# A change to a kernel

A Trainium2 kernel in Tile for eight cores. Each change is traced through the code before it is run; then its result is given, and at the end why.

## The inputs

From the reference program:

~~~python
D_MODEL = 1024
BATCH = 1
SEQ = 1024
DEPTH = 1
D_MIX = D_MODEL
D_CONV = D_MIX // 2
N_CONV_HEADS = 8
CONV_WIDTH = 31
D_POOL = D_MIX - D_CONV
POOL_WINDOWS = (2, 4, 8, 16)
N_POOL_GROUPS = len(POOL_WINDOWS)
POOL_GROUP_DIM = D_POOL // N_POOL_GROUPS
D_IN = 2 * D_CONV + D_POOL
D_FF = 2816
FFN_CONV_WIDTH = 3
EPS = 1e-6
kernel_name = "hybrid_conformer_pool_convffn_block"
_drawn_inputs = setup_float32
def setup_float32(seed: int = 0) -> dict:
    key = jax.random.key(0)
    ks = jax.random.split(key, 17)
    f32 = jnp.float32
    L = DEPTH
    def nrm(k, shape, scale):
        return jax.random.normal(k, shape, f32) * scale
    return {
        "x": jax.random.normal(ks[0], (BATCH, SEQ, D_MODEL), f32),
        "norm_mix_g": 1.0 + nrm(ks[1], (L, D_MODEL), 0.05),
        "w_in": nrm(ks[2], (L, D_MODEL, D_IN), D_MODEL ** -0.5),
        "conv_a_w": nrm(ks[3], (L, CONV_WIDTH, D_CONV), CONV_WIDTH ** -0.5),
        "conv_a_b": nrm(ks[4], (L, D_CONV), 0.02),
        "ln_a_g": 1.0 + nrm(ks[5], (L, D_CONV), 0.05),
        "ln_a_b": nrm(ks[6], (L, D_CONV), 0.02),
        "pool_w": nrm(ks[7], (L, N_POOL_GROUPS, POOL_GROUP_DIM, POOL_GROUP_DIM), POOL_GROUP_DIM ** -0.5),
        "pool_scale": 1.0 + nrm(ks[8], (L, D_POOL), 0.1),
        "w_out": nrm(ks[9], (L, D_MIX, D_MODEL), D_MIX ** -0.5),
        "norm_ffn_g": 1.0 + nrm(ks[10], (L, D_MODEL), 0.05),
        "w_up": nrm(ks[11], (L, D_MODEL, 2 * D_FF), D_MODEL ** -0.5),
        "conv_f_w": nrm(ks[12], (L, FFN_CONV_WIDTH, D_FF), FFN_CONV_WIDTH ** -0.5),
        "conv_f_b": nrm(ks[13], (L, D_FF), 0.02),
        "w_down": nrm(ks[14], (L, D_FF, D_MODEL), D_FF ** -0.5),
        "norm_final_g": 1.0 + nrm(ks[15], (D_MODEL,), 0.05),
    }
def setup_float32(seed=0):
    import zlib
    import numpy as np
    out = dict(_drawn_inputs(seed))
    spreads = {}
    factors = {'conv_a_b': 3.925, 'ln_a_b': 7.258, 'conv_f_b': 6.64}
    for name, (base, spread) in spreads.items():
        noise = np.random.default_rng([zlib.crc32(name.encode()), seed]).standard_normal(out[name].shape)
        drawn = base * np.exp(spread * noise) if base else spread * noise
        out[name] = __import__('jax').numpy.asarray(drawn.astype(out[name].dtype))
    for name, factor in factors.items():
        out[name] = (out[name] * factor).astype(out[name].dtype)
    return out
def setup_inputs():
    return {k: jnp.asarray(v).astype(jnp.bfloat16) for k, v in setup_float32(0).items()}
~~~

## The kernel

This version passes the check below. Parts that the changes do not touch are left out, as marked.

~~~python
import ml_dtypes
import numpy as np
from concourse import mybir, bass
from concourse.masks import make_identity
from concourse.replica_groups import get_cc_xor_peer_info
BF = mybir.dt.bfloat16
F32 = mybir.dt.float32
ACT = mybir.ActivationFunctionType
ALU = mybir.AluOpType
ET = mybir.EngineType
EPS = 1e-6
WINDOWS = (2, 4, 8, 16)
FFH = 1408
NT = 11
TABW = 2 * 288
# ... lines 16 to 25 left out
def _table():
    t = np.zeros((8, 128, TABW), np.float32)
    for r in range(8):
        first = r < 2
        for gs in range(2):
            w = WINDOWS[2 * (r % 2) + gs]
            base = 288 * gs
            for o in range(-2, 256):
# ... lines 34 to 36 left out
                for s in range(o - w + 1, o + 1):
# ... lines 38 to 43 left out
                    elif s < 128:
# ... lines 45 to 49 left out
def _masks():
    t = np.ones((8, 128, 2), np.float32)
    t[0:2, :, 0] = 0.0
    t[0, :, 1] = 0.0
    return t.reshape(8 * 128, 2)
def kernel(tc, ins, outs):
    nc = tc.nc
    PE = nc.tensor
    V = nc.vector
    A = nc.scalar
    G = nc.gpsimd
    SP = nc.sync
    tab_d = nc.inline_tensor(_table(), name="postab")
    msk_d = nc.inline_tensor(_masks(), name="posmask")
    with (
        tc.tile_pool(name="sb", bufs=1) as sb,
        tc.tile_pool(name="ps", bufs=1, space=bass.MemoryType.PSUM) as ps,
        tc.manual_schedule(engines={ET.PE, ET.DVE, ET.Activation, ET.Pool, ET.SP}),
    ):
        def bank(i, shape, dt=F32, name=None):
            return ps.tile(shape, dt, tag=f"b{i}", name=name or f"bk{i}")
        def peer(arm, x):
            p = get_cc_xor_peer_info(arm.logical, x, node_id_4=arm.node_id_4)
            return dict(pid=p.peer_pid, routing_id=p.peer_routing_id, dma_engine_mask=p.peer_dma_mask)
        def rows(nm):
            return ins[nm][0].rearrange("(k p) -> k p", p=128)
        def after(dma, inst):
            tc.add_manual_dep(dma.ins, inst.ins.name, mybir.DependencyInfo(mybir.DependencyClass.Sync, mybir.DependencyReason.DATA), reason="load pacing")
        def mm(out, lhsT, rhs, start, stop):
            return PE.matmul(out, lhsT, rhs, start=start, stop=stop, skip_group_check=True)
        def scaled(eng, out, in_, col):
            if eng is A:
                return A.activation(out, in_, ACT.Copy, scale=col)
            return eng.tensor_scalar(out=out, in0=in_, scalar1=col, scalar2=None, op0=ALU.mult)
        ident = sb.tile([128, 128], BF, name="ident")
        make_identity(nc, ident[:])
        vt0 = sb.tile([8, 128], BF, name="vt0")
        vt1 = sb.tile([64, 128], BF, name="vt1")
        vt2 = sb.tile([62, 128], BF, name="vt2")
        A.dma_start(out=vt0[:], in_=rows("norm_mix_g"))
        A.dma_start(out=vt2[:], in_=ins["conv_a_w"][0].rearrange("k (c p) -> (k c) p", p=128))
        A.preload_act_table_set("silu_and_others")
        small = [(0, "norm_ffn_g", 8), (8, "conv_a_b", 2), (10, "pool_scale", 2), (12, "ln_a_g", 4), (16, "ln_a_b", 4), (20, "conv_f_b", 11)]
        for r0, nm, n in small:
            G.dma_start(out=vt1[r0:r0 + n, :], in_=rows(nm))
        G.dma_start(out=vt1[31:64, :], in_=ins["conv_f_w"][0].rearrange("k (c p) -> (k c) p", p=128))
        pid = SP.partition_id()
        xp = sb.tile([128, 2, 1024], BF, name="xp")
        xh = sb.tile([32, 1024], BF, name="xh")
        SP.dma_start(out=xp[:, 0, :], in_=ins["x"][0, bass.ds((pid // 2) * 256, 128), :])
        SP.dma_start(out=xp[:, 1, :], in_=ins["x"][0, bass.ds((pid // 2) * 256 + 128, 128), :])
        SP.dma_start(out=xh[:], in_=ins["x"][0, bass.ds((((pid // 2) + 3) % 4) * 256 + 224, 32), :])
        xhq = sb.tile([128, 256], BF, name="xhq")
        SP.dma_start(out=xhq[:], in_=ins["x"][0, bass.ds((((pid // 2) + 3) % 4) * 256 + 224, 32), :].rearrange("t (q c) -> (t q) c", q=4))
        tabm = sb.tile([128, 2], F32, name="tabm")
        w_in = sb.tile([128, 8, 3, 256], BF, name="w_in", tag="wbig")
        wi = ins["w_in"][0].rearrange("(k p) n -> p k n", p=128)
        hs = pid % 2
        for j, c in ((0, 512), (1, 0), (2, 1024)):
            for k in (0, 4):
                SP.dma_start(out=w_in[:, k:k + 4, j, :], in_=wi[:, k:k + 4, bass.ds(hs * 256 + c, 256)])
            if j == 0:
                SP.dma_start(out=tabm[:], in_=msk_d[bass.ds(pid * 128, 128), :])
        tab = sb.tile([128, TABW], BF, name="tab")
        SP.dma_start(out=tab[:], in_=tab_d[bass.ds(pid * 128, 128), :])
        pw = sb.tile([128, 2, 128], BF, name="pw")
        SP.dma_start(out=pw[:], in_=ins["pool_w"][0].rearrange("g c d -> c g d"))
        xo = sb.tile([128, 1024], BF, name="xo")
        xo2 = sb.tile([2, 1024], BF, name="xo2")
        SP.dma_start(out=xo[:], in_=ins["x"][0, bass.ds(pid * 128, 128), :])
        SP.dma_start(out=xo2[:], in_=ins["x"][0, bass.ds(((pid + 7) % 8) * 128 + 126, 2), :])
        w_out = sb.tile([128, 8, 1024], BF, name="w_out", tag="wout")
        wo = ins["w_out"][0].rearrange("(k p) n -> p k n", p=128)
        SP.dma_start(out=w_out[:, 4:6, :], in_=wo[:, bass.ds(hs * 2 + 4, 2), :])
        SP.dma_start(out=w_out[:, 6:8, :], in_=wo[:, bass.ds(6 - hs * 2, 2), :])
        SP.dma_start(out=w_out[:, 0:2, :], in_=wo[:, bass.ds(hs * 2, 2), :])
        SP.dma_start(out=w_out[:, 2:4, :], in_=wo[:, bass.ds(2 - hs * 2, 2), :])
        half = pid // 4
        wu = ins["w_up"][0].rearrange("(k p) n -> p k n", p=128)
        wg = sb.tile([128, 8, FFH], BF, name="wg")
# ... lines 130 to 136 stand in the diff
                if only is None or q == only:
# ... lines 138 to 145 stand in the diff
        vp = V.partition_id()
        hv, hgv = vp % 2, vp // 4
        ha = A.partition_id() % 2
        o512 = sb.tile([128, 128], BF, name="o512")
        V.memset(o512[:], 1.0 / 512)
        o1024 = sb.tile([128, 1], BF, name="o1024")
        V.memset(o1024[:], 1.0 / 1024)
        onesf = sb.tile([128, 128], F32, name="onesf")
        V.memset(onesf[:], 1.0)
        mhalf = sb.tile([128, 3], F32, name="mhalf")
        V.memset(mhalf[:], -0.5)
        Wp = sb.tile([128, 4, 2, 8], F32, name="Wp")
        V.memset(Wp[:], 0.0)
        R = sb.tile([128, 4, 2, 288], BF, name="R")
        for s in range(1, 4):
            V.memset(R[32 * s:32 * s + 32, :, :, 0:8 * s], 0.0)
        eye4 = sb.tile([128, 32], BF, name="eye4")
        for s in range(4):
            V.tensor_copy(eye4[32 * s:32 * s + 32, :], ident[32 * s:32 * s + 32, 32 * s:32 * s + 32])
        T4 = sb.tile([128, 4, 32], F32, name="T4")
        E4 = sb.tile([128, 32], F32, name="E4")
        V.tensor_reduce(out=E4[:], in_=ident[:].rearrange("p (t q) -> p t q", q=4), axis=mybir.AxisListType.X, op=ALU.add)
        V.tensor_copy(T4[:], E4[:].unsqueeze(1).broadcast_to([128, 4, 32]))
        x1z = sb.tile([128, 8, 2, 128], BF, name="x1z")
        V.memset(x1z[:], 0.0)
        yr = sb.tile([128, 4, 130], BF, name="yr")
# ... lines 172 to 181 stand in the diff
                for _ in range(n):
                    PE.matmul(t[:], wz[:, 0:128], wz[:], start=True, stop=True)
            warm(7, 4, "warm0")
            gmp = bank(4, [128, 8], BF, "gmp")
            PE.transpose(gmp[:], vt0[:], ident[0:8, 0:8])
            warm(6, 1, "warm0b")
            gm = sb.tile([128, 8], F32, name="gm")
            V.tensor_copy(gm[:], gmp[:])
            wps = bank(3, [128, 4, 62], F32, "wps")
            for s in range(4):
                for j in range(4):
                    mm(wps[32 * s:32 * s + 32, j, :], vt2[:, 32 * j:32 * j + 32], ident[0:62, 0:62], j == 0, True)
            for s in range(4):
                q0 = 1 if s == 3 else 0
                k0 = 23 - 8 * s + q0
                A.activation(Wp[32 * s:32 * s + 32, :, :, q0:8].rearrange("p j c q -> p j q c"),
                             wps[32 * s:32 * s + 32, :, 2 * k0:2 * (k0 + 8 - q0)].rearrange("p j (q c) -> p j q c", c=2), ACT.Copy, scale=0.5)
            S = sb.tile([128, 4, 16, 32], BF, name="S")
            def build(j):
                G.tensor_tensor(
                    out=S[:, j, :, :], in0=eye4[:].unsqueeze(1).broadcast_to([128, 16, 32]),
                    in1=Wp[:, j, :, :].rearrange("p c q -> p (c q)").unsqueeze(2).broadcast_to([128, 16, 32]), op=ALU.mult)
            warm(7, 1, "warm1")
            pt = [bank(i, [128, 3, 288], BF, f"pt{i}") for i in range(3)]
            for c0, cn, src in ((32, 128, xp[:, 0, :]), (160, 128, xp[:, 1, :]), (0, 32, xh[:])):
                for k in range(8):
                    PE.transpose(pt[k // 3][:, k % 3, c0:c0 + cn], src[:, k * 128:k * 128 + 128], ident[0:cn, 0:cn])
            warm(7, 1, "warm2")
            junk = sb.tile([128, 1024], BF, name="junk")
            ss = sb.tile([128, 3], F32, name="ss")
            for b in range(2):
                A.activation(junk[:], xp[:, b, :], ACT.Square, scale=1.0 / 32, accum_out=ss[:, b:b + 1])
            ssq = sb.tile([128, 1], F32, name="ssq")
            A.activation(junk[:, 0:256], xhq[:], ACT.Square, scale=1.0 / 32, accum_out=ssq[:])
            build(0)
            build(1)
            ms = sb.tile([128, 3], F32, name="ms")
            rs = sb.tile([128, 3], F32, name="rs")
            hT = sb.tile([128, 8, 288], BF, name="hT")
            ig = [bank(4 + m, [128, 288], F32, f"ig{m}") for m in range(2)]
            iv = [bank(6 + m, [128, 288], F32, f"iv{m}") for m in range(2)]
            ssp = bank(3, [128, 1], F32, "ssp")
            for k in range(8):
                scaled(V, hT[:, k, :], pt[k // 3][:, k % 3, :], gm[:, k:k + 1])
                for m in range(2):
                    mm(ig[m][:], w_in[:, k, 0, m * 128:m * 128 + 128], hT[:, k, :], k == 0, k == 7)
                if k == 1:
                    mm(ssp[:], T4[:].rearrange("p q c -> p (q c)"), ssq[:], True, True)
                if k == 4:
                    V.tensor_scalar(out=ms[:, 0:2], in0=ss[:, 0:2], scalar1=EPS, scalar2=None, op0=ALU.add)
                    V.tensor_scalar(out=ms[:, 2:3], in0=ssp[:], scalar1=EPS, scalar2=None, op0=ALU.add)
                    G.tensor_tensor(out=rs[:], in0=ms[:], in1=mhalf[:], op=ALU.pow)
            build(2)
            build(3)
            hg = G.partition_id() // 4
            dgx = sb.tile([128, 288], F32, name="dgx")
            V.tensor_scalar(out=dgx[:, 32:160], in0=ident[:], scalar1=rs[:, 0:1], scalar2=None, op0=ALU.mult)
            V.tensor_scalar(out=dgx[:, 160:288], in0=ident[:], scalar1=rs[:, 1:2], scalar2=None, op0=ALU.mult)
            V.tensor_scalar(out=dgx[0:32, 0:32], in0=ident[0:32, 0:32], scalar1=rs[0:32, 2:3], scalar2=tabm[0:32, 0:1], op0=ALU.mult, op1=ALU.mult)
            def val(m):
                for k in range(8):
                    mm(iv[m][:], w_in[:, k, 1, m * 128:m * 128 + 128], hT[:, k, :], k == 0, k == 7)
            pvp = bank(2, [128, 64], BF, "pvp")
            PE.transpose(pvp[:], vt1[:], ident[0:64, 0:64])
            pv = sb.tile([128, 64], F32, name="pv")
            V.tensor_copy(pv[:], pvp[:])
            gf = pv[:, 0:8]
            cab, psc = pv[:, 8:10], pv[:, 10:12]
            cfb, cfw = pv[:, 20:31], pv[:, 31:64]
            gfb = sb.tile([128, 5, 130], BF, name="gfb")
            G.tensor_copy(gfb[:], gf[:, 3:8].unsqueeze(2).broadcast_to([128, 5, 130]))
            rb = bank(3, [128, 288], F32, "rb")
            mm(rb[:, 32:288], onesf[:], dgx[:, 32:288], True, False)
            mm(rb[:, 0:32], onesf[0:32, :], dgx[0:32, 0:32], False, True)
            rbs = sb.tile([128, 288], F32, name="rbs")
            A.copy(rbs[:], rb[:])
            val(0)
            val(1)
            hh = sb.tile([128, 2, 288], BF, name="hh")
            gn = sb.tile([128, 2, 288], F32, name="gn")
            vr = sb.tile([128, 2, 288], F32, name="vr")
            for m in range(2):
                V.tensor_tensor(out=gn[:, m, :], in0=ig[m][:], in1=rbs[:], op=ALU.mult)
                A.activation(gn[:, m, :], gn[:, m, :], ACT.Tanh, scale=0.5)
# ... lines 266 to 299 stand in the diff
                for q in range(8):
# ... lines 301 to 351 stand in the diff
                return yo[:, c, :] if c < 2 else yr[:, c - 2, :]
            def stats(cts, first):
                for b, c0 in ((0, 0), (1, 2)):
                    for i in range(2):
                        for c in cts:
                            t = yq[:, c, :] if i else yc(c)
                            mm(st[:, 2 * i + b:2 * i + b + 1], t[:, c0:c0 + 128], o512[:, 0:1], first, c == 3)
# ... lines 359 to 388 stand in the diff
                A.activation(ym[:, c, :], z[:, c, :], ACT.Silu, bias=lnb[:, c:c + 1], scale=lng[:, c:c + 1])
            for c in range(4):
                proj(c, ym[:, c, :], c == 3)
            x1b = sb.tile([128, 8, 130], BF, name="x1b")
            for m in range(3):
                scaled(A, h2[:, 0, m, :], pxs(m), gf[:, m:m + 1])
            V.tensor_tensor(out=h2[:, 0, 3:6, :], in0=px[1][:], in1=gfb[:, 0:3, :], op=ALU.mult)
            sent = V.tensor_tensor(out=h2[:, 0, 6:8, :], in0=px[2][:, 0:2, :], in1=gfb[:, 3:5, :], op=ALU.mult)
            load_up(4, 2, sent, only=1)
            for arm in tc.SwitchCoreId([ET.Pool], n=128):
                cc.remote_dma(h2[:, 1, :, :], h2[:, 0, :, :], remote_sem=cc.sems[2], **peer(arm, 4))
            cc.wait_inc(cc.sems[2], 8, acquire=[h2[:, 1, :, :]])
            sq = sb.tile([128, 8, 130], BF, name="sq")
            A.copy(x1b[:, 0:3, :], px[0][:])
            V.tensor_copy(x1b[:, 3:6, :], px[1][:])
            V.tensor_copy(x1b[:, 6:8, :], px[2][:, 0:2, :])
            A.activation(sq[:, 0:3, :], x1b[:, 0:3, :], ACT.Square)
            A.activation(sq[:, 3:8, :], x1b[:, 3:8, :], ACT.Square)
            aT = sb.tile([128, NT, 2, 128], BF, name="aT")
            pgs, pls = {}, {}
            def up(i, o):
                for k in range(8):
                    mm(pgs[i][:, o, :], wg[:, k, i * 128:i * 128 + 128], h2[:, o, k, :], k == 0 and o.start == 0, k == 7)
                for k in range(8):
                    mm(pls[i][:, o, :], wv[:, k, i * 128:i * 128 + 128], h2[:, o, k, 2:130], k == 0 and o.start == 0, k == 7)
            def up_banks(i):
                bg, bl = (0, 1) if i == 2 else (4 + (i + (i > 2)) % 2, 6 + (i + (i > 2)) % 2)
                pgs[i] = bank(bg, [128, 2, 130], F32, f"pg{i}")
                pls[i] = bank(bl, [128, 2, 128], F32, f"pl{i}")
            for i in range(3):
                up_banks(i)
            up(0, slice(0, 1))
            up(1, slice(0, 1))
            st2 = bank(3, [128, 2], F32, "st2")
            for m in range(8):
                for b, c0 in ((0, 0), (1, 2)):
                    mm(st2[:, b:b + 1], sq[:, m, c0:c0 + 128], o1024[:], m == 0 and b == 0, m == 7)
            v2 = sb.tile([128, 2], F32, name="v2")
            V.tensor_scalar(out=v2[:], in0=st2[:], scalar1=EPS, scalar2=None, op0=ALU.add)
            r2 = sb.tile([128, 2], F32, name="r2")
            G.tensor_tensor(out=r2[:], in0=v2[:], in1=mhalf[:, 0:2], op=ALU.pow)
            dg2 = sb.tile([128, 130], F32, name="dg2")
# ... lines 431 to 455 stand in the diff
                b, c, w = pieces[n]
                pd[n] = bank((0, 1, 2, 3, 4)[n], [128, w], F32, f"pd{n}")
                for m in range(w // 128):
                    mm(pd[n][:, m * 128:m * 128 + 128], x1z[:, c // 128 + m, b, :], ident[:], m == 0, False)
            T = {}
            def tiles(i):
                T[i] = dict(
                    gs=sb.tile([128, 2, 130], F32, name=f"gs_{i}", tag="gs", bufs=3),
                    t0=sb.tile([128, 2, 128], F32, name=f"t0_{i}", tag="t0", bufs=3),
                    t1=sb.tile([128, 2, 128], F32, name=f"t1_{i}", tag="t1", bufs=2),
                    sg=sb.tile([128, 2, 128], BF, name=f"sg_{i}", tag="sg", bufs=2),
                    vb=sb.tile([128, 2, 128], BF, name=f"vb_{i}", tag="vb", bufs=3))
            def value(i):
                A.copy(T[i]["vb"][:], pls[i][:])
            def gate(i):
                gs, t0 = T[i]["gs"], T[i]["t0"]
                V.tensor_tensor(out=gs[:], in0=pgs[i][:], in1=rbF[:], op=ALU.mult)
                scaled(A, t0[:], gs[:, :, 0:128], cfw[:, i:i + 1])
            def taps(i):
                gs, t0, t1, sg, vb = (T[i][n] for n in ("gs", "t0", "t1", "sg", "vb"))
                V.scalar_tensor_tensor(out=t1[:], in0=gs[:, :, 1:129], scalar=cfw[:, 11 + i:12 + i], in1=t0[:], op0=ALU.mult, op1=ALU.add)
                V.scalar_tensor_tensor(out=t1[:], in0=gs[:, :, 2:130], scalar=cfw[:, 22 + i:23 + i], in1=t1[:], op0=ALU.mult, op1=ALU.add)
                A.activation(sg[:], t1[:], ACT.Silu, bias=cfb[:, i:i + 1])
                last = i == NT - 1
                eng, h = (V, hgv) if last else (G, hg)
                for o, c in ((0, h * 64), (1, 64 - h * 64)):
                    src = pls[i][:, o, :] if last else vb[:, o, :]
                    eng.tensor_tensor(out=aT[:, i, :, bass.ds(c, 64)], in0=sg[:, o, :].rearrange("p (b t) -> p b t", b=2),
# ... lines 484 to 594 stand in the diff
~~~

## The check

Each version is built for the chip and then run in the instruction-level simulator with its race detector on. The run must end, and the outputs must be finite and agree with the reference within bounds. A version can fail by a data race, a semaphore race, a deadlock, NaN or inf, wrong values, a read of memory that it has not written, or a refusal by the build. The simulator fills memory that was never written with NaN and refuses most reads of bytes that still belong to an earlier tile. Tile gives a tile its slot at its first write; tiles of one tag take their slots in the order in which the code first writes them, while other ready work may be reordered; a deadlock over slots is found when the kernel is built.

## Change 1, to the kernel above

~~~diff
--- before.py
+++ after.py
@@ -130,7 +130,7 @@
         wv = sb.tile([128, 8, FFH], BF, name="wv")
         wd = sb.tile([128, NT, 1024], BF, name="wd", tag="wbig")
         wdd = ins["w_down"][0].rearrange("(k p) n -> p k n", p=128)
-        gfin = sb.tile([128, 1024], BF, name="gfin")
+        gfin = sb.tile([128, 512], BF, name="gfin")
         def load_up(c0, cn, inst=None, only=None):
             s, n = c0 * 128, cn * 128
             for q, (w, o) in enumerate(((wg, 0), (wv, 2816))):
@@ -138,8 +138,9 @@
                     d = SP.dma_start(out=w[:, :, s:s + n], in_=wu[:, :, bass.ds(half * FFH + (o + s), n)])
                     if inst is not None:
                         after(d, inst)
-        def load_down(c0, cn):
-            SP.dma_start(out=wd[:, c0:c0 + cn, :], in_=wdd[:, c0:c0 + cn, :])
+        def load_down(j, c0, cn):
+            col = (1 - half) * 512 if j == 0 else half * 512
+            SP.dma_start(out=wd[:, c0:c0 + cn, j * 512:j * 512 + 512], in_=wdd[:, c0:c0 + cn, bass.ds(col, 512)])
         load_up(0, 2, only=0)
         wz = sb.tile([128, 512], BF, name="wz")
         V.memset(wz[:], 0.0)
@@ -172,10 +173,10 @@
         ysend = sb.tile([128, 4, 130], BF, name="ysend")
         h2 = sb.tile([128, 2, 8, 130], BF, name="h2")
         rbF = sb.tile([128, 2, 130], F32, name="rbF")
-        precv = sb.tile([128, 2, 1024], BF, name="precv")
-        every = sb.tile([128, 4, 2, 1024], BF, name="every")
-        psend = sb.tile([128, 2, 1024], BF, name="psend")
-        ob = sb.tile([128, 2, 1024], BF, name="ob")
+        precv = sb.tile([128, 2, 512], BF, name="precv")
+        psend = sb.tile([128, 2, 512], BF, name="psend")
+        every = sb.tile([128, 4, 2, 2, 516], BF, name="every")
+        snd = sb.tile([128, 2, 516], BF, name="snd")
         with tc.collective(replica_groups=[list(range(8))], shared_outs=[yr[:], h2[:], rbF[:], precv[:], every[:]], sems=11) as cc:
             def warm(b, n, name):
                 t = bank(b, [128, 512], F32, name)
@@ -266,34 +267,29 @@
             def glu(m):
                 V.tensor_tensor(out=vr[:, m, :], in0=iv[m][:], in1=rbs[:], op=ALU.mult)
                 V.scalar_tensor_tensor(out=hh[:, m, :], in0=gn[:, m, :], scalar=1.0, in1=vr[:, m, :], op0=ALU.add, op1=ALU.mult)
-            def spread(m, who):
-                for s in range(4):
-                    for j in range(4):
-                        o = R[32 * s:32 * s + 32, j, m, 8 * s:288]
-                        i = hh[32 * j:32 * j + 32, m, 0:288 - 8 * s]
-                        e = who[s * 4 + j]
-                        if e == "A":
-                            A.copy(o, i)
-                        else:
-                            (G if e == "G" else V).tensor_copy(o, i)
-            pn = [bank(0, [128, 256], F32, "pn0"), bank(1, [128, 256], F32, "pn1"), bank(4, [128, 256], F32, "pn2")]
+            def spread(m, banks):
+                for j in range(4):
+                    t = bank(banks[j], [128, 264], F32, f"sel{m}{j}")
+                    for s in range(4):
+                        mm(t[32 * s:32 * s + 32, :], ident[:, 32 * j:32 * j + 32], hh[:, m, 24 - 8 * s:288 - 8 * s], True, True)
+                    if j % 2:
+                        A.copy(R[:, j, m, 24:288], t[:])
+                    else:
+                        V.tensor_copy(R[:, j, m, 24:288], t[:])
+            pn = [bank(2, [128, 256], F32, "pn0"), bank(3, [128, 256], F32, "pn1"), bank(4, [128, 256], F32, "pn2")]
             xn = sb.tile([128, 3, 256], BF, name="xn")
-            glu(0)
-            spread(0, "VAVGVAVVVAVGVAVG")
-            glu(1)
-            for b in range(2):
+            def pnorm(b):
                 for k in range(8):
                     mm(pn[b][:], hT[:, k, 32 + 128 * b:160 + 128 * b], w_in[:, k, 2, :], k == 0, k == 7)
-            for kk in range(2):
-                for j in range(4):
-                    mm(pn[2][32 * j:32 * j + 32, :], hT[:, 4 * kk + j, 0:32], w_in[:, 4 * kk + j, 2, :], kk == 0, kk == 1)
+            glu(0)
+            glu(1)
+            spread(0, (0, 1, 2, 3))
+            pnorm(0)
             scaled(A, xn[:, 0, :], pn[0][:], rs[:, 0:1])
-            spread(1, "VAVGVAVVVGVGVVVG")
-            scaled(A, xn[:, 1, :], pn[1][:], rs[:, 1:2])
-            scaled(A, xn[:, 2, :], pn[2][:], rs[:, 2:3])
-            pc = [bank(6 + i, [128, 258], F32, f"pc{i}") for i in range(2)]
-            pb = [bank(2 + i, [128, 258], F32, f"pb{i}") for i in range(2)]
-            pm = [bank(4 + i, [128, 258], F32, f"pm{i}") for i in range(2)]
+            spread(1, (4, 5, 0, 1))
+            pc = [bank(7 - i, [128, 258], F32, f"pc{i}") for i in range(2)]
+            pb = [bank(i, [128, 258], F32, f"pb{i}") for i in range(2)]
+            pm = [bank(5 - i, [128, 258], F32, f"pm{i}") for i in range(2)]
             dT = sb.tile([128, 2, 258], BF, name="dT")
             yo = sb.tile([128, 4, 130], BF, name="yo")
             def conv(ct):
@@ -301,51 +297,27 @@
                     for j in range(4):
                         mm(pc[ct][32 * j:32 * j + 32, :], S[:, j, ct * 8 + q, :], R[:, j, ct, 23 + q:281 + q], q == 0, q == 7)
             conv(0)
-            for g in range(2):
-                b0 = 288 * g
-                gc = slice(g * 128, g * 128 + 128)
-                mm(pb[g][:, 0:17], xn[:, 2, gc], tab[:, b0:b0 + 17], True, False)
-                mm(pb[g][:, 2:145], xn[:, 0, gc], tab[:, b0 + 17:b0 + 160], False, False)
-                mm(pb[g][:, 130:258], xn[:, 1, gc], tab[:, b0 + 160:b0 + 288], False, True)
+            conv(1)
             V.tensor_scalar(out=ysend[:, 0, :], in0=pc[0][:, bass.ds(128 - hv * 128, 130)], scalar1=cab[:, 0:1], scalar2=None, op0=ALU.add)
-            A.copy(dT[:, 0, :], pb[0][:])
-            V.tensor_copy(dT[:, 1, :], pb[1][:])
-            conv(1)
-            for g in range(2):
-                mm(pm[g][:], pw[:, g, :], dT[:, g, :], True, True)
             A.activation(ysend[:, 1, :], pc[1][:, bass.ds(128 - ha * 128, 130)], ACT.Identity, bias=cab[:, 1:2])
             for arm in tc.SwitchCoreId([ET.Pool], n=128):
                 cc.remote_dma(yr[:, 0:2, :], ysend[:, 0:2, :], remote_sem=cc.sems[0], **peer(arm, 1))
             cc.wait_inc(cc.sems[0], 16, acquire=[yr[:, 0:2, :]])
-            scaled(V, ysend[:, 2, :], pm[0][:, bass.ds(128 - hv * 128, 130)], psc[:, 0:1])
-            scaled(A, ysend[:, 3, :], pm[1][:, bass.ds(128 - ha * 128, 130)], psc[:, 1:2])
-            for arm in tc.SwitchCoreId([ET.Pool], n=128):
-                cc.remote_dma(yr[:, 2:4, :], ysend[:, 2:4, :], remote_sem=cc.sems[1], **peer(arm, 1))
-            cc.wait_inc(cc.sems[1], 16, acquire=[yr[:, 2:4, :]])
             V.tensor_scalar(out=yo[:, 0, :], in0=pc[0][:, bass.ds(hv * 128, 130)], scalar1=cab[:, 0:1], scalar2=None, op0=ALU.add)
             A.activation(yo[:, 1, :], pc[1][:, bass.ds(ha * 128, 130)], ACT.Identity, bias=cab[:, 1:2])
-            scaled(V, yo[:, 2, :], pm[0][:, bass.ds(hv * 128, 130)], psc[:, 0:1])
-            scaled(A, yo[:, 3, :], pm[1][:, bass.ds(ha * 128, 130)], psc[:, 1:2])
             yq = sb.tile([128, 4, 130], BF, name="yq")
-            own = A.activation(yq[:, 0:2, :], yo[:, 0:2, :], ACT.Square)
-            load_up(0, 2, own, only=1)
-            load_up(2, 2)
-            load_up(4, 2, only=0)
+            A.activation(yq[:, 0:2, :], yo[:, 0:2, :], ACT.Square)
+            pnorm(1)
+            for kk in range(2):
+                for j in range(4):
+                    mm(pn[2][32 * j:32 * j + 32, :], hT[:, 4 * kk + j, 0:32], w_in[:, 4 * kk + j, 2, :], kk == 0, kk == 1)
+            scaled(V, xn[:, 1, :], pn[1][:], rs[:, 1:2])
+            scaled(A, xn[:, 2, :], pn[2][:], rs[:, 2:3])
             lng = sb.tile([128, 4], F32, name="lng")
             lnb = sb.tile([128, 4], F32, name="lnb")
             for t, c in ((lng, 12), (lnb, 16)):
                 V.tensor_copy(t[:, 0:2], pv[:, bass.ds(hv * 2 + c, 2)])
                 V.tensor_copy(t[:, 2:4], pv[:, bass.ds(c + 2 - hv * 2, 2)])
-            px = [bank(i, [128, 3, 130], F32, f"px{i}") for i in range(3)]
-            def pxs(m):
-                return px[m // 3][:, m % 3, :]
-            for m in range(8):
-                mm(pxs(m)[:, 2:130], xo[:, m * 128:m * 128 + 128], ident[:], m % 3 == 0, False)
-            for m in range(8):
-                mm(pxs(m)[:, 0:2], xo2[:, m * 128:m * 128 + 128], ident[0:2, 0:2], False, False)
-            def proj(k, src, stop=False):
-                for m in range(8):
-                    mm(pxs(m), w_out[:, k, m * 128:m * 128 + 128], src, False, stop)
             st = bank(3, [128, 4], F32, "st")
             mb = bank(7, [128, 130], F32, "mb")
             def yc(c):
@@ -359,30 +331,59 @@
                             first = False
                 for c in cts:
                     mm(mb[:], o512[:], yc(c), c == 0, c == 3)
-            proj(4, yo[:, 2, :])
             stats((0, 1), True)
+            for g in range(2):
+                b0 = 288 * g
+                gc = slice(g * 128, g * 128 + 128)
+                mm(pb[g][:, 0:17], xn[:, 2, gc], tab[:, b0:b0 + 17], True, False)
+                mm(pb[g][:, 2:145], xn[:, 0, gc], tab[:, b0 + 17:b0 + 160], False, False)
+                mm(pb[g][:, 130:258], xn[:, 1, gc], tab[:, b0 + 160:b0 + 288], False, True)
             A.activation(yq[:, 2:4, :], yr[:, 0:2, :], ACT.Square)
+            V.tensor_copy(dT[:, 0, :], pb[0][:])
+            V.tensor_copy(dT[:, 1, :], pb[1][:])
             stats((2, 3), False)
             mu2 = sb.tile([128, 2], F32, name="mu2")
             A.activation(mu2[:], st[:, 0:2], ACT.Square)
+            for g in range(2):
+                mm(pm[g][:], pw[:, g, :], dT[:, g, :], True, True)
             mbs = sb.tile([128, 130], F32, name="mbs")
             A.copy(mbs[:], mb[:])
             ve = sb.tile([128, 2], F32, name="ve")
             V.scalar_tensor_tensor(out=ve[:], in0=st[:, 2:4], scalar=EPS, in1=mu2[:], op0=ALU.add, op1=ALU.subtract)
             rl = sb.tile([128, 2], F32, name="rl")
             G.tensor_tensor(out=rl[:], in0=ve[:], in1=mhalf[:, 0:2], op=ALU.pow)
+            for g in range(2):
+                scaled(A, ysend[:, 2 + g, :], pm[g][:, bass.ds(128 - ha * 128, 130)], psc[:, g:g + 1])
+            for arm in tc.SwitchCoreId([ET.Pool], n=128):
+                cc.remote_dma(yr[:, 2:4, :], ysend[:, 2:4, :], remote_sem=cc.sems[1], **peer(arm, 1))
+            cc.wait_inc(cc.sems[1], 16, acquire=[yr[:, 2:4, :]])
+            own = scaled(A, yo[:, 2, :], pm[0][:, bass.ds(ha * 128, 130)], psc[:, 0:1])
+            load_up(0, 2, own, only=1)
+            load_up(2, 2)
+            load_up(4, 2, only=0)
+            scaled(A, yo[:, 3, :], pm[1][:, bass.ds(ha * 128, 130)], psc[:, 1:2])
             z = sb.tile([128, 4, 130], F32, name="z")
             for c in range(4):
                 V.tensor_tensor(out=z[:, c, :], in0=yc(c), in1=mbs[:], op=ALU.subtract)
-            proj(5, yo[:, 3, :])
-            proj(6, yr[:, 2, :])
-            proj(7, yr[:, 3, :])
             dg = sb.tile([128, 130], F32, name="dg")
             V.tensor_scalar(out=dg[:, 2:130], in0=ident[:], scalar1=rl[:, 1:2], scalar2=None, op0=ALU.mult)
             V.tensor_scalar(out=dg[:, 0:2], in0=ident[:, 0:2], scalar1=rl[:, 0:1], scalar2=None, op0=ALU.mult)
-            lb = bank(4, [128, 130], F32, "lb")
+            px = [bank(i, [128, 3, 130], F32, f"px{i}") for i in range(3)]
+            def pxs(m):
+                return px[m // 3][:, m % 3, :]
+            for m in range(8):
+                mm(pxs(m)[:, 2:130], xo[:, m * 128:m * 128 + 128], ident[:], m % 3 == 0, False)
+            for m in range(8):
+                mm(pxs(m)[:, 0:2], xo2[:, m * 128:m * 128 + 128], ident[0:2, 0:2], False, False)
+            def proj(k, src, stop=False):
+                for m in range(8):
+                    mm(pxs(m), w_out[:, k, m * 128:m * 128 + 128], src, False, stop)
+            proj(4, yo[:, 2, :])
+            proj(5, yo[:, 3, :])
+            lb = bank(6, [128, 130], F32, "lb")
             mm(lb[:], onesf[:], dg[:], True, True)
-            warm(6, 3, "warm3")
+            proj(6, yr[:, 2, :])
+            proj(7, yr[:, 3, :])
             ym = sb.tile([128, 4, 130], BF, name="ym")
             for c in range(4):
                 V.tensor_tensor(out=z[:, c, :], in0=z[:, c, :], in1=lb[:], op=ALU.mult)
@@ -431,25 +432,30 @@
             V.tensor_scalar(out=dg2[:, 2:130], in0=ident[:], scalar1=r2[:, 1:2], scalar2=None, op0=ALU.mult)
             V.tensor_scalar(out=dg2[:, 0:2], in0=ident[:, 0:2], scalar1=r2[:, 0:1], scalar2=tabm[:, 1:2], op0=ALU.mult, op1=ALU.mult)
             up(2, slice(0, 1))
+            up(0, slice(1, 2))
             rb2 = bank(3, [128, 130], F32, "rb2")
             mm(rb2[:], onesf[:], dg2[:], True, True)
             scaled_ = A.copy(rbF[:, 0, :], rb2[:])
             load_up(6, 2, scaled_)
             load_up(8, 3)
-            load_down(0, 4)
-            load_down(4, 4)
-            load_down(8, 3)
-            SP.dma_start(out=gfin[:], in_=ins["norm_final_g"][:].partition_broadcast(128))
+            load_down(0, 0, 6)
+            load_down(0, 6, 5)
+            load_down(1, 0, 6)
+            load_down(1, 6, 5)
+            SP.dma_start(out=gfin[:], in_=ins["norm_final_g"][bass.ds(half * 512, 512)].partition_broadcast(128))
             for arm in tc.SwitchCoreId([ET.Pool], n=128):
                 cc.remote_dma(rbF[:, 1, :], rbF[:, 0, :], remote_sem=cc.sems[3], **peer(arm, 4))
             cc.wait_inc(cc.sems[3], 8, acquire=[rbF[:, 1, :]])
             riv = sb.tile([128, 128], F32, name="riv")
             V.reciprocal(riv[:], rbF[:, 0, 2:130])
-            for b in range(2):
-                G.tensor_tensor(out=x1z[:, :, b, bass.ds(hg * 64, 64)], in0=x1b[:, :, 2 + 64 * b:66 + 64 * b],
-                                in1=riv[:, 64 * b:64 * b + 64].unsqueeze(1).broadcast_to([128, 8, 64]), op=ALU.mult)
+            for j, m0 in ((0, 4 - hg * 4), (1, hg * 4)):
+                for b in range(2):
+                    G.tensor_tensor(out=x1z[:, 4 * j:4 * j + 4, b, bass.ds(hg * 64, 64)], in0=x1b[:, bass.ds(m0, 4), 2 + 64 * b:66 + 64 * b],
+                                    in1=riv[:, 64 * b:64 * b + 64].unsqueeze(1).broadcast_to([128, 4, 64]), op=ALU.mult)
             rc = sb.tile([1, 2, 128], F32, name="rc")
             rts = sb.tile([128, 2], F32, name="rts")
+            for o, c in ((0, hg * 64), (1, 64 - hg * 64)):
+                G.tensor_copy(rc[:, :, bass.ds(c, 64)], rbF[0:1, o, 2:130].rearrange("p (b t) -> p b t", b=2))
             pieces = [(0, 0, 512), (0, 512, 512), (1, 0, 512), (1, 512, 256), (1, 768, 256)]
             pd = {}
             def residual(n):
@@ -484,111 +490,103 @@
                                       in1=src.rearrange("p (b t) -> p b t", b=2), op=ALU.mult)
             for i in range(3):
                 tiles(i)
+            value(0)
+            for i in (1, 2):
                 up(i, slice(1, 2))
-                value(i)
-            for i in range(3):
-                gate(i)
-            for o, c in ((0, hg * 64), (1, 64 - hg * 64)):
-                G.tensor_copy(rc[:, :, bass.ds(c, 64)], rbF[0:1, o, 2:130].rearrange("p (b t) -> p b t", b=2))
-            for i in range(3):
-                taps(i)
+            value(1)
+            gate(0)
+            gate(1)
+            taps(0)
+            value(2)
+            gate(2)
+            taps(1)
+            taps(2)
             rt = bank(3, [128, 2], F32, "rt")
             for i in range(3, NT):
                 tiles(i)
                 up_banks(i)
                 up(i, slice(0, 2))
-                if i == 4:
+                if i == 5:
                     for b in range(2):
                         mm(rt[:, b:b + 1], rc[:, b, :], onesf[0:1, 0:1], b == 0, b == 1)
-                    A.copy(rts[:], rt[:])
-                if i == 5:
                     residual(0)
                     residual(1)
                     residual(2)
+                if i == 6:
                     residual(3)
+                if i == NT - 1:
+                    taps(i - 1)
                 gate(i)
                 if i < NT - 1:
                     value(i)
-                taps(i)
-            ov = outs[0][0].rearrange("(h r b t) d -> b r h t d", h=2, r=4, b=2)
-            ff = sb.tile([128, 4, 1024], F32, name="ff", tag="wout")
-            fin = [ff[:, b, :] for b in range(2)]
-            fg = [ff[:, 2 + b, :] for b in range(2)]
-            fs = sb.tile([128, 5], F32, name="fs")
-            fv = [sb.tile([128, 1], F32, name=f"fv{b}") for b in range(2)]
-            fr = [sb.tile([128, 1], F32, name=f"fr{b}") for b in range(2)]
+                if i == 5:
+                    A.copy(rts[:], rt[:])
+                if 3 < i < NT - 1:
+                    taps(i - 1)
+            taps(NT - 1)
+            A.preload_act_table_set("sqrt_and_others")
+            ov = outs[0][0].rearrange("(h r b t) (c d) -> b r h t c d", h=2, r=4, b=2, c=2)
+            fin = sb.tile([128, 2, 512], F32, name="fin")
+            fs = sb.tile([128, 3], F32, name="fs")
             def down(n, ks=range(NT)):
                 b, c, w = pieces[n]
                 if n == 4:
                     residual(n)
                 for k in ks:
                     mm(pd[n][:], aT[:, k, b, :], wd[:, k, c:c + w], False, k == NT - 1)
-            def send(n, eng):
+            def exchange(n):
+                b = pieces[n][0]
+                scaled(A, psend[:, b, :], pd[n][:], rts[:, b:b + 1])
+                for arm in tc.SwitchCoreId([ET.Pool], n=128):
+                    cc.remote_dma(precv[:, b, :], psend[:, b, :], remote_sem=cc.sems[4 + b], **peer(arm, 4))
+                cc.wait_inc(cc.sems[4 + b], 8, acquire=[precv[:, b, :]])
+            def total(n, q):
                 b, c, w = pieces[n]
-                if eng is A:
-                    scaled(A, psend[:, b, c:c + w], pd[n][:], rts[:, b:b + 1])
-                else:
-                    scaled(V, psend[:, b, c:c + w], pd[n][:], rts[:, b:b + 1])
+                cs = slice(c - 512, c - 512 + w)
+                V.scalar_tensor_tensor(out=fin[:, b, cs], in0=pd[n][:], scalar=rts[:, b:b + 1], in1=precv[:, b, cs], op0=ALU.mult, op1=ALU.add)
+                A.activation(junk[:, cs], fin[:, b, cs], ACT.Square, scale=1.0 / 32, accum_out=fs[:, q:q + 1])
+                V.tensor_tensor(out=snd[:, b, cs], in0=fin[:, b, cs], in1=gfin[:, cs], op=ALU.mult)
+            def gather(b, sem, c0, c1):
                 for arm in tc.SwitchCoreId([ET.Pool], n=128):
-                    cc.remote_dma(precv[:, b, c:c + w], psend[:, b, c:c + w], remote_sem=cc.sems[4 + n], **peer(arm, 4))
-                cc.wait_inc(cc.sems[4 + n], 8, acquire=[precv[:, b, c:c + w]])
-            def add(n):
-                b, c, w = pieces[n]
-                cs = slice(c, c + w)
-                V.scalar_tensor_tensor(out=fin[b][:, cs], in0=pd[n][:], scalar=rts[:, b:b + 1], in1=precv[:, b, cs], op0=ALU.mult, op1=ALU.add)
-            def square(n):
-                b, c, w = pieces[n]
-                cs = slice(c, c + w)
-                A.activation(junk[:, cs], fin[b][:, cs], ACT.Square, scale=1.0 / 32, accum_out=fs[:, n:n + 1])
-            def weigh(n):
-                b, c, w = pieces[n]
-                cs = slice(c, c + w)
-                V.tensor_tensor(out=fg[b][:, cs], in0=fin[b][:, cs], in1=gfin[:, cs], op=ALU.mult)
-            def scale(b):
-                A.activation(ob[:, b, 0:448], fg[b][:, 0:448], ACT.Copy, scale=fr[b][:])
-                V.tensor_scalar(out=ob[:, b, 448:1024], in0=fg[b][:, 448:1024], scalar1=fr[b][:], scalar2=None, op0=ALU.mult)
-            def gather(b):
-                for arm in tc.SwitchCoreId([ET.Pool, ET.SP], n=128):
                     r = arm.logical % 8
-                    if r in (1, 2, 3):
-                        cc.remote_dma(every[:, r, b, :], ob[:, b, :], remote_sem=cc.sems[9 + b], **peer(arm, r))
-                    elif r == 0:
-                        SP.dma_start(out=ov[b, 0], in_=ob[:, b, :])
-                        cc.wait_inc(cc.sems[9 + b], 48, acquire=[every[:, :, b, :]])
-                        for q in range(1, 4):
-                            SP.dma_start(out=ov[b, q], in_=every[:, q, b, :])
+                    if r:
+                        cc.remote_dma(every[:, r % 4, b, r // 4, c0:c1], snd[:, b, c0:c1], remote_sem=cc.sems[sem], **peer(arm, r))
+            def sums(ap):
+                return ap[..., 512:514].bitcast(F32)
+            def finish(b, waits):
+                q = sb.tile([128, 4, 1], F32, name=f"q{b}")
+                f = sb.tile([128, 4, 1], F32, name=f"f{b}")
+                for arm in tc.SwitchCoreId([ET.Pool, ET.SP, ET.DVE, ET.Activation], n=128):
+                    if arm.logical % 8 == 0:
+                        for sem, c0, c1 in waits:
+                            cc.wait_inc(cc.sems[sem], 80, acquire=[every[:, 1:4, b, 0, c0:c1], every[:, :, b, 1, c0:c1]])
+                        V.scalar_tensor_tensor(out=q[:, 0, :], in0=sums(snd[:, b, :]), scalar=EPS, in1=sums(every[:, 0, b, 1, :]), op0=ALU.add, op1=ALU.add)
+                        V.scalar_tensor_tensor(out=q[:, 1:4, :], in0=sums(every[:, 1:4, b, 0, :]), scalar=EPS, in1=sums(every[:, 1:4, b, 1, :]), op0=ALU.add, op1=ALU.add)
+                        A.activation(q[:], q[:], ACT.Sqrt)
+                        V.reciprocal(f[:], q[:])
+                        for r in range(4):
+                            if r == 0:
+                                V.tensor_scalar(out=every[:, 0, b, 0, 0:512], in0=snd[:, b, 0:512], scalar1=f[:, 0, :], scalar2=None, op0=ALU.mult)
+                                V.tensor_scalar(out=every[:, 0, b, 1, 0:512], in0=every[:, 0, b, 1, 0:512], scalar1=f[:, 0, :], scalar2=None, op0=ALU.mult)
+                            else:
+                                V.tensor_scalar(out=every[:, r, b, :, 0:512], in0=every[:, r, b, :, 0:512], scalar1=f[:, r, :], scalar2=None, op0=ALU.mult)
+                            SP.dma_start(out=ov[b, r], in_=every[:, r, b, :, 0:512])
             down(0, range(NT - 1))
+            down(1, range(NT - 1))
             down(0, range(NT - 1, NT))
-            send(0, A)
-            down(1)
-            send(1, A)
-            add(0)
-            square(0)
-            weigh(0)
-            add(1)
-            square(1)
-            weigh(1)
-            V.scalar_tensor_tensor(out=fv[0][:], in0=fs[:, 0:1], scalar=EPS, in1=fs[:, 1:2], op0=ALU.add, op1=ALU.add)
+            exchange(0)
+            down(1, range(NT - 1, NT))
+            total(1, 0)
+            V.tensor_copy(sums(snd[:, 0, :]), fs[:, 0:1])
+            gather(0, 6, 0, 514)
             down(2)
-            send(2, A)
-            G.tensor_tensor(out=fr[0][:], in0=fv[0][:], in1=mhalf[:, 0:1], op=ALU.pow)
-            scale(0)
+            exchange(2)
             down(3)
-            send(3, A)
-            gather(0)
+            finish(0, [(6, 0, 514)])
+            total(3, 1)
+            gather(1, 7, 0, 256)
             down(4)
-            send(4, A)
-            add(2)
-            square(2)
-            weigh(2)
-            add(3)
-            square(3)
-            weigh(3)
-            V.scalar_tensor_tensor(out=fs[:, 2:3], in0=fs[:, 2:3], scalar=EPS, in1=fs[:, 3:4], op0=ALU.add, op1=ALU.add)
-            add(4)
-            square(4)
-            weigh(4)
-            V.tensor_tensor(out=fv[1][:], in0=fs[:, 2:3], in1=fs[:, 4:5], op=ALU.add)
-            G.tensor_tensor(out=fr[1][:], in0=fv[1][:], in1=mhalf[:, 0:1], op=ALU.pow)
-            scale(1)
-            gather(1)
+            total(4, 2)
+            V.tensor_tensor(out=sums(snd[:, 1, :]), in0=fs[:, 1:2], in1=fs[:, 2:3], op=ALU.add)
+            gather(1, 8, 256, 514)
+            finish(1, [(7, 0, 256), (8, 256, 514)])
~~~

### Trace

1. The hunks in diff order.
   - `gfin` shrinks to 512 columns. `load_down` takes a column half `j` and loads `wd` with the peer's columns first.
   - `precv` and `psend` are halved, `every` becomes `[128,4,2,2,516]`, `snd` is new, `ob` goes.
   - `spread` becomes selection matmuls into PSUM banks and one copy to `R[:, j, m, 24:288]` per `j`. `pn`, `pc`, `pb` and `pm` change banks.
   - The pooling branch moves after the conv exchange, and `px`/`proj` move later. `lb` goes to bank 6.
   - `up(0, slice(1, 2))` moves up, `x1z` is filled in halves permuted by `hg`, and `rc` is filled earlier.
   - The FFN loop is re-ordered with `taps` one trip late.
   - The tail becomes `exchange`, `total`, `gather`, `finish` on semaphores 4 to 8 and a Sqrt table.

2. `wd` and `x1z` permutation. On a core with `half = 0`, `j = 0` loads columns `(1 - 0) * 512 = 512` into `wd[..., 0:512]`, and `j = 1` loads column 0 into `512:1024`. With `hg = 0`, `x1z[:, 0:4]` takes `x1b` from `m0 = 4`, which is model columns 512 to 1023. With `half = 1`, `col` is 0 and `m0` is 0. Both halves agree, so `pieces` 0 and 2 hold the peer's columns and 1, 3, 4 hold the core's own. `gfin` loads at `half * 512`, the own columns.

3. The new `spread`. Old code copied `hh[32j.., m, 0:288 - 8s]` to `R[32s.., j, m, 8s:288]`, so `s = 0` filled columns 0 to 287. New code does `mm(t[32 * s:32 * s + 32, :], ident[:, 32 * j:32 * j + 32], hh[:, m, 24 - 8 * s:288 - 8 * s], True, True)`. The widths are 264 for every `s`: 24:288, 16:280, 8:272, 0:264. The bank holds 264 × 4 = 1056 bytes, under 2 KiB. Each `s` lands in its own quadrant, and the Trainium skill's page on PSUM says `first_mm` clears only the quadrants written, so the four groups do not disturb one another. `t[c]` for quadrant `s` is `hh[24 - 8s + c]`, stored at R column `24 + c`, so column `x` holds `hh[x - 8s]`. The mapping is the old one for columns 24 to 287.

4. Do the readers stay inside 24:288? The conv reads `R[:, j, ct, 23 + q:281 + q]` for `q` in 0 to 7. For `q = 1` it is 24 to 281, for `q = 4` it is 27 to 284, and for `q = 7` it is 30 to 287. For `q = 0` it is columns 23 to 280, so column 23 is outside what the new copies write.

5. Who else writes column 23? The only other visible writer is `V.memset(R[32 * s:32 * s + 32, :, :, 0:8 * s], 0.0)` for `s` in 1 to 3. It covers 0:8 on partitions 32 to 63, 0:16 on 64 to 95, and 0:24 on 96 to 127. Column 23 is therefore zero on `s = 3` only. On partitions 0 to 95 no line writes it: the old copies did, at `hh[23]`, `hh[15]` and `hh[7]`. The changed lines around `R` do not widen the memset.

6. Is the column masked by a zero weight? `q0 = 1 if s == 3 else 0`, so the zero tap at `q = 0` is only on quadrant 3. Quadrants 0, 1, 2 carry taps 23, 15 and 7 at `q = 0`. A zero weight would not remove a NaN from a product in any case. All 128 partitions of `R[:, j, ct, 23:281]` are the moving operand of the first matmul of each group, so output column 0 of `pc[0]` and `pc[1]` takes in the unwritten bytes on every core.

7. Does output column 0 matter? `ysend` reads `pc[0][:, bass.ds(128 - hv * 128, 130)]` and `yo` reads `bass.ds(hv * 128, 130)`. One of the two starts at 0 on every core, so the column reaches `yo` or the peer's `yr`. `stats` with `c0 = 0` sums it, and `rl`, `dg`, `lb` and `ym` follow. Nothing discards it. The read itself precedes all of that.

8. Banks around `spread`. `sel00` to `sel03` take banks 0 to 3 after `pt0`, `pt1`, `pvp` and `rb` have been read. `pn0` is first written in bank 2 by `pnorm(0)`, after `sel02` in PE order. `spread(1)` uses 4, 5, 0, 1, after `gn` has read `ig`. `pc` takes 7 and 6 after `glu` read `iv`. `pb` follows `sel12`/`sel13` in 0 and 1, and `pm` takes 5 and 4 after `sel11` and `pn2`. First writes run in the code's order on each tag, so no cycle shows.

9. Later banks. `st` follows `pn1` in bank 3, `mb` follows `pc[0]` in 7 after its two readers, `px` takes 0 to 2 after `pb` and `pn0`, and `lb` follows `pc[1]` in 6. The order of uses is the code's.

10. Semaphore 6. `gather` sends to `r` = 1 to 7. Arms 1 to 3 add 16 each, as the old count of 48 for three shows, and arms 4 to 7 add 8 each, as the exchange over arm 4 waits for 8. That sums to 48 + 32 = 80, the wait in `finish`. Semaphores 7 and 8 carry one such set each, and 4 and 5 one exchange each.

11. The tail's operands. `sums` views columns 512:514 of bf16 as one fp32; the byte offset within a 516-element row is 1024 and each row is 1032 bytes, both multiples of 4. `total(1, 0)` and `total(3, 1)`, `total(4, 2)` fill `snd[:, 0]` and `snd[:, 1]` before their gathers. `every[:, 0, b, 0]` is written by `finish` before its store. These close.

12. Space. `every` grows from 16384 to 16512 bytes per partition, `fin` and `snd` add 4096 and 2064, while `ob`, half of `precv`, `psend` and `gfin` release 4096 + 2048 + 2048 + 1024. The sum is below the old total.

13. Weighing. No race, deadlock or refusal shows in the printed lines. The first fault met is certain on every schedule: the `q = 0` conv matmul reads column 23 of `R` on partitions 0 to 95, which the narrowed copy no longer writes. It would surface as the simulator's NaN fill; the root is the read of never-written memory, which is the forecast.

Verdict before the run: it reads memory that it has not written, or goes out of bounds (chance of passing: 4 in 100).

### Result

The version read memory that it had not written, or went out of bounds.

~~~text
concourse.bass_interp.WorkerFailure: Worker process crashed during simulation: 1 (exit code 1), 2 (exit code 1), 3 (exit code 1), 4 (exit code 1), 5 (exit code 1), 6 (exit code 1), 7 (exit code 1), 8 (exit code 1)
Worker 1 raised RuntimeError: Attempt to read data for sbuf tensor R_172 (id: 30) accessed memory that's partially uninitialized
(The other workers' errors are in this exception's `raised`, and on stderr.)
~~~

## Trying a fix

Steps 4 and 5 found this fault. The message's tensor R_172 is the tile `R`, reported by worker 1. At `q = 0` the conv reads column 23, which the 24:288 copies omit; partitions 0 to 95 therefore need `hh` columns 23, 15 and 7 there.

~~~diff
--- before.py
+++ after.py
@@ -270,11 +270,14 @@
             def spread(m, banks):
                 for j in range(4):
-                    t = bank(banks[j], [128, 264], F32, f"sel{m}{j}")
+                    t = bank(banks[j], [128, 265], F32, f"sel{m}{j}")
                     for s in range(4):
-                        mm(t[32 * s:32 * s + 32, :], ident[:, 32 * j:32 * j + 32], hh[:, m, 24 - 8 * s:288 - 8 * s], True, True)
+                        o = s // 3
+                        mm(t[32 * s:32 * s + 32, o:265], ident[:, 32 * j:32 * j + 32], hh[:, m, 23 + o - 8 * s:288 - 8 * s], True, True)
                     if j % 2:
-                        A.copy(R[:, j, m, 24:288], t[:])
+                        A.copy(R[:, j, m, 24:288], t[:, 1:265])
+                        A.copy(R[0:96, j, m, 23:24], t[0:96, 0:1])
                     else:
-                        V.tensor_copy(R[:, j, m, 24:288], t[:])
+                        V.tensor_copy(R[:, j, m, 24:288], t[:, 1:265])
+                        V.tensor_copy(R[0:96, j, m, 23:24], t[0:96, 0:1])
             pn = [bank(2, [128, 256], F32, "pn0"), bank(3, [128, 256], F32, "pn1"), bank(4, [128, 256], F32, "pn2")]
             xn = sb.tile([128, 3, 256], BF, name="xn")
~~~

Quadrants 0 to 2 now select 265 columns and supply column 23; quadrant 3 selects 264 from bank column 1 and keeps its zero from the memset, so the unwritten element of `t` is never read. The bank needs 1060 bytes and no tile in SBUF grows. Eight small copies are added, without new bank order. The main risk is a second fault in the rewritten exchange tail, such as the count of 80, that the early stop hid. Chance of passing: 75 in 100.

The patched version produced NaN or inf.

~~~text
concourse.bass_interp.WorkerFailure: Worker process crashed during simulation: 2 (exit code 1)
Worker 2 raised bass_rust.NonfiniteError: snd_194 has 1 nan elements, 0.0015199416342412452%
~~~

### A second try, on top of the first

The run shows no error on `R`; the first fault is gone and one it hid now shows. Worker 2 names `snd_194`, the tile `snd`. One element in 0.0015199416342412452% is 65792, which is 128 × 514: likely the bf16 view `snd[:, 0, 0:514]` of `gather(0, 6, 0, 514)`. A NaN in `fin` would spoil columns of `snd` too, and its sum's upper half. A single one fits the low 16 bits of a finite fp32 that `sums` stores by bitcast: read as bf16, they can have every exponent bit set. The change set this off by carrying raw fp32 in a bf16 tile. The repair tried here sends finite bf16 values, so column 512 gets the rounded sum and column 513 the remainder, which `finish` adds back. The same slip in `snd[:, 1]` is mended.

~~~diff
--- before.py
+++ after.py
@@ -555,6 +555,9 @@
                     if r:
                         cc.remote_dma(every[:, r % 4, b, r // 4, c0:c1], snd[:, b, c0:c1], remote_sem=cc.sems[sem], **peer(arm, r))
-            def sums(ap):
-                return ap[..., 512:514].bitcast(F32)
+            def part(ap, i):
+                return ap[..., 512 + i:513 + i]
+            def pack(b, src):
+                V.tensor_copy(part(snd[:, b, :], 0), src)
+                V.tensor_tensor(out=part(snd[:, b, :], 1), in0=src, in1=part(snd[:, b, :], 0), op=ALU.subtract)
             def finish(b, waits):
                 q = sb.tile([128, 4, 1], F32, name=f"q{b}")
@@ -564,6 +567,8 @@
                         for sem, c0, c1 in waits:
                             cc.wait_inc(cc.sems[sem], 80, acquire=[every[:, 1:4, b, 0, c0:c1], every[:, :, b, 1, c0:c1]])
-                        V.scalar_tensor_tensor(out=q[:, 0, :], in0=sums(snd[:, b, :]), scalar=EPS, in1=sums(every[:, 0, b, 1, :]), op0=ALU.add, op1=ALU.add)
-                        V.scalar_tensor_tensor(out=q[:, 1:4, :], in0=sums(every[:, 1:4, b, 0, :]), scalar=EPS, in1=sums(every[:, 1:4, b, 1, :]), op0=ALU.add, op1=ALU.add)
+                        for o, u, w in ((q[:, 0, :], snd[:, b, :], every[:, 0, b, 1, :]), (q[:, 1:4, :], every[:, 1:4, b, 0, :], every[:, 1:4, b, 1, :])):
+                            V.scalar_tensor_tensor(out=o, in0=part(u, 0), scalar=EPS, in1=part(w, 0), op0=ALU.add, op1=ALU.add)
+                            V.tensor_tensor(out=o, in0=o, in1=part(u, 1), op=ALU.add)
+                            V.tensor_tensor(out=o, in0=o, in1=part(w, 1), op=ALU.add)
                         A.activation(q[:], q[:], ACT.Sqrt)
                         V.reciprocal(f[:], q[:])
@@ -581,5 +586,5 @@
             down(1, range(NT - 1, NT))
             total(1, 0)
-            V.tensor_copy(sums(snd[:, 0, :]), fs[:, 0:1])
+            pack(0, fs[:, 0:1])
             gather(0, 6, 0, 514)
             down(2)
@@ -591,5 +596,6 @@
             down(4)
             total(4, 2)
-            V.tensor_tensor(out=sums(snd[:, 1, :]), in0=fs[:, 1:2], in1=fs[:, 2:3], op=ALU.add)
+            V.tensor_tensor(out=fs[:, 1:2], in0=fs[:, 1:2], in1=fs[:, 2:3], op=ALU.add)
+            pack(1, fs[:, 1:2])
             gather(1, 8, 256, 514)
             finish(1, [(7, 0, 256), (8, 256, 514)])
~~~

Both trailing columns now hold finite bf16 values, and the pair keeps about 16 significant bits of each sum, well beyond what the bf16 output shows. Sends keep their 514 columns and counts, and no tile grows. The vector instructions added in the arm are ordinary reads after the same waits. What remains open is the rest of the tail behind this stop: the count of 80, the in-place scaling of `every`, and the output stores. Chance of passing: 82 in 100.

The patched version passed the check.

The pass confirms both patches together; the patched version was not run on a chip. It cures the read of column 23 and sends finite bf16 parts. It gives up exact fp32 transport of the sums, keeping about 16 significant bits, and adds eight copies. The count of 80 and the in-place scaling raised no error. The memsets of `R` for `s` = 1 and 2 cover columns that `conv` does not read, before the change as after it.

## Why change 1 failed

The first deciding rule is the check's: no read of memory that was never written. Before the change `spread` wrote `8 * s:288`, which with the memset covered every column of `R`.

A chip would be harmed by that fault (not run): the taps at `q = 0` on quadrants 0 to 2 are live weights, so stale bytes would enter output column 0 of `pc`, which every core uses in `yo` or sends.

The second rule is also the check's, which fails a version for NaN, and the second run shows it applied to `snd`. The message names no column: that the element is a packed half is inferred from the size of the view and from the pass once the packing alone was changed. A finite fp32 promises nothing about its low 16 bits read as bf16. Before the change every core summed whole rows in its own `fs`, which was not sent; the exchanges carried values, not packed bits. A plain copy would carry those bytes unchanged, so nothing printed shows harm on a chip from this form. As far as the printed code shows, the second patch answers the check alone, while the first mends a fault that a chip would meet.

The trace in hindsight. Steps 4 and 5 decided the first fault: 23 + 0 = 23 against a copy starting at 24, and a memset that reaches column 23 only on partitions 96 to 127. Step 6 rightly showed that the weights there are not zero.

Three sentences do not stand. Step 10 has `gather` send to `r` = 1 to 7: under `if r:` the cores with `r` = 1 to 7 are the senders, and `peer(arm, r)` takes each to the core with `r` = 0, whose count is the one summed. Step 13 expected the fault to surface as the NaN fill, while the simulator refused the read itself. Step 11's "These close" tested only byte alignment and writers; the second run stopped on those packed bits.

Recounted: step 3's 264 columns and 1056 bytes, and step 12's balance, where `every`, `fin` and `snd` add 128 + 4096 + 2064 bytes against 9216 released. The patched version passed with step 10's count of 80 unchanged.

To carry over. When a copy's destination range is narrowed to one common start, compare that start with the lowest index that any reader reaches on any loop trip, partition group by partition group, counting any memset that covers only some groups. When fp32 bits ride in a bf16 tile, ask what each half reads as in the type of every access, sends included.
